# A change to a kernel

A Trainium2 kernel in Tile. Each change is traced through the code before it is run; then its result is given, and at the end why.

## The inputs

From the reference program:

~~~python
D_MODEL = 1024
BATCH = 1
SEQ = 256
DEPTH = 2
GRID_W = 64
CTX_LEN = 256
Q_BLOCK = 128
ROPE_BASE = 10000.0
EPS = 1e-6
DIFF_HEADS = 4
DIFF_HEAD_DIM = 64
DIFF_V_DIM = 2 * DIFF_HEAD_DIM
HYENA_WIDTH = 256
HYENA_ORDER = 2
HYENA_SHORT = 3
FILT_EMB = 33
FILT_HIDDEN = 64
DECAY_TARGET = 1e-2
FAST_DECAY = 0.3
SLOW_DECAY = 1.5
CONF_WIDTH = 256
CONF_KERNEL = 31
MLA_HEADS = 4
MLA_Q_RANK = 256
MLA_KV_RANK = 128
MLA_NOPE = 64
MLA_ROPE = 32
MLA_V = 64
MLA_SCALE = (MLA_NOPE + MLA_ROPE) ** -0.5
N_BRANCH = 4
N_EXPERTS = 16
EC_CAPACITY = 2
EXPERT_HIDDEN = 1024
DIFF_QK_W = DIFF_HEADS * 2 * DIFF_HEAD_DIM
DIFF_V_W = DIFF_HEADS * DIFF_V_DIM
HYENA_PROJ = (HYENA_ORDER + 1) * HYENA_WIDTH
CONF_PROJ = 2 * CONF_WIDTH
GATE_PROJ = N_BRANCH * D_MODEL
IN_SPLITS = (DIFF_QK_W, DIFF_QK_W, DIFF_V_W, HYENA_PROJ, CONF_PROJ, MLA_Q_RANK, MLA_KV_RANK, MLA_ROPE, GATE_PROJ)
BRANCH_WIDTHS = (DIFF_V_W, HYENA_WIDTH, CONF_WIDTH, MLA_HEADS * MLA_V)
~~~

The reference program's inputs, by name, type and shape:

~~~text
x: float32 [1, 256, 1024]
c: float32 [1, 1024]
ctx: float32 [1, 256, 1024]
c_ctx: float32 [1024]
ada_w: float32 [2, 1024, 6144]
ada_b: float32 [2, 6144]
norm_mix_g: float32 [2, 1024]
norm_ffn_g: float32 [2, 1024]
w_in: float32 [2, 1024, 7328]
diff_lambda: float32 [2, 4, 64]
diff_subln_g: float32 [2, 128]
hyena_short_w: float32 [2, 3, 768]
hyena_short_b: float32 [2, 768]
filt_w1: float32 [2, 33, 64]
filt_b1: float32 [2, 64]
filt_freq: float32 [2, 2, 64]
filt_w2: float32 [2, 64, 64]
filt_b2: float32 [2, 64]
filt_w3: float32 [2, 64, 1024]
hyena_skip: float32 [2, 2, 256]
conf_dw_w: float32 [2, 31, 256]
conf_ln_g: float32 [2, 256]
conf_ln_b: float32 [2, 256]
mla_q_norm_g: float32 [2, 256]
mla_kv_norm_g: float32 [2, 128]
mla_w_uq: float32 [2, 256, 384]
mla_w_ukv: float32 [2, 128, 512]
w_branch: float32 [2, 1280, 1024]
w_out: float32 [2, 1024, 1024]
w_router: float32 [2, 1024, 16]
w_exp_in: float32 [2, 16, 1024, 2048]
w_exp_out: float32 [2, 16, 1024, 1024]
final_norm_g: float32 [1024]
~~~

## The kernel

This version passes the check below. Parts that the changes do not touch are left out, as marked.

~~~python
import math
from contextlib import ExitStack
import numpy as np
import concourse.bass as bass
import concourse.tile as tile
from concourse import mybir
from concourse._compat import with_exitstack
F32 = mybir.dt.float32
F32R = mybir.dt.float32r
U32 = mybir.dt.uint32
AF = mybir.ActivationFunctionType
OP = mybir.AluOpType
AX = mybir.AxisListType
D = 1024
KC = 8
SEQ = 256
NT = 512
DEPTH = 2
GRID_W = 64
# ... lines 20 to 23 left out
CAP = 32
TAPS = 31
TWO_PI_HI = 6.28125
TWO_PI_MID = float(np.floor((2 * math.pi - TWO_PI_HI) * 2.0 ** 20) / 2.0 ** 20)
TWO_PI_LO = float(np.float32(2 * math.pi - TWO_PI_HI - TWO_PI_MID))
ROUND = 1.5 * 2.0 ** 23
_COLS = [("g_mix", 8), ("g_ffn", 8), ("short_w", 18), ("short_b", 6), ("conf_w", 2 * TAPS), ("ln_g", 2), ("ln_b", 2),
         ("qn_g", 2), ("kvn_g", 1), ("subln", 1), ("fb1", 1), ("fb2", 1), ("fr1", 1), ("fr2", 1), ("router", 128)]
_COFF, _n = {}, 0
for _k, _w in _COLS:
    _COFF[_k] = (_n, _w)
    _n += _w
NCL = _n
NCOL = DEPTH * NCL + 16
# ... lines 38 to 44 stand in the diff
        o[k] = (n, w)
        n += w
    return o, n
_OA, NTA = _offsets(_TA)
_OB, NTB = _offsets(_TB)
_OC, NTC = _offsets(_TC)
_OD, NTD = _offsets(_TD)
def _rope(rot):
    f = np.float32
    rows = SEQ // GRID_W
    row = np.repeat(np.arange(rows), GRID_W).astype(f)
    col = np.tile(np.arange(GRID_W), rows).astype(f)
    nf = rot // 4
    inv = (f(10000.0) ** (-np.arange(nf, dtype=f) / f(nf))).astype(f)
    ang = np.concatenate([row[:, None] * inv, col[:, None] * inv], axis=-1).astype(f)
    return np.cos(ang).astype(f).T, np.sin(ang).astype(f).T
def _tables():
# ... lines 62 to 71 left out
    cs, sn = _rope(64)
    b["cosd"] = np.tile(cs, (4, 1))
# ... lines 74 to 80 left out
    cs, sn = _rope(32)
    cm, sm = np.ones((128, 256)), np.zeros((128, 256))
    cm[64:80], cm[80:96] = cs, cs
# ... lines 84 to 86 left out
    for i in range(16):
        rm[80 + i, 64 + i] = -1.0
        rm[64 + i, 80 + i] = 1.0
    b["rm"] = rm
    n, n2 = SEQ, 2 * SEQ
    t = np.arange(n)
    f = np.arange(n)
    def chunks(m):
        return m.reshape(2, 128, n).transpose(1, 0, 2).reshape(128, 2 * n)
    ang = 2 * math.pi * ((t[:, None] * f[None, :]) % n2) / n2
# ... lines 97 to 107 stand in the diff
    c["ci"], c["si"] = chunks(ci), chunks(si)
# ... lines 109 to 115 stand in the diff
    z = np.concatenate([tl, np.cos(fr * w), -np.sin(fr * w)], axis=-1).astype(g)
    zt = np.zeros((128, 256))
    zt[:33] = z.T
    d["zt"] = zt
    out = []
    for tab, src in ((_TA, a), (_TB, b), (_TC, c), (_TD, d)):
        out.append(np.concatenate([np.asarray(src[k], np.float32) for k, _ in tab], axis=1))
    return out
_DBG = None
class Ev:
    def __init__(self, t=None):
        self.t = t
class Order:
# ... lines 129 to 131 left out
    def load(self, mb):
        self.dma = max(self.dma, self.t["pe"]) + mb * 2.95
        return self.dma + 2.0
    def run(self, gens):
        live = [[g, 0.0, None, None] for g in gens]
        while live:
            best = None
            for th in live:
                if th[2] is not None:
                    if th[2].t is None:
# ... lines 142 to 146 left out
                if best is None or th[1] < best[1]:
                    best = th
            assert best is not None, [th[0].__name__ for th in live]
# ... lines 150 to 166 left out
def _a(n):
    return 0.19 + n / 1200
def _d(n):
    return 0.07 + n / 960
def _q(n):
    return 0.1 + n / 480
@with_exitstack
def kernel_body(ctx: ExitStack, tc: tile.TileContext, x, ctxt, cols, skip, lamb, fng, ta, tb, tcn, td,
                       fw1, fw2, fw3, ada_w, ada_b, w_in, w_uq, w_ukv, w_branch, w_out, w_ei, w_eo, out):
    nc = tc.nc
    PS = bass.MemoryType.PSUM
    const = ctx.enter_context(tc.tile_pool(name="const", bufs=1))
# ... lines 179 to 187 left out
    def psc():
        return ps("psc", 3)
# ... lines 190 to 200 left out
    def tokens(t):
        return (ctxt if t < 2 else x)[(t % 2) * 128:(t % 2 + 1) * 128, :]
    tat = const.tile([128, NTA], F32, name="tat")
    nc.sync.dma_start(tat, ta)
    def dump(name, ap):
        if _DBG is not None:
            d = nc.dram_tensor("dbg_" + name, list(ap.shape), F32, kind="ExternalOutput").ap()
            _DBG.append("dbg_" + name)
            nc.sync.dma_start(d, ap.bitcast(F32) if ap.dtype == F32R else ap)
    def T(o, t, key):
        a, w = o[key]
# ... lines 212 to 215 left out
    ones = const.tile([128, 128], F32, name="ones")
    nc.vector.memset(ones, 1.0)
    mhalf = const.tile([128, 8], F32, name="mhalf")
    nc.vector.memset(mhalf, -0.5)
    def col(l, key):
        a, w = _COFF[key]
        return colt[:, l * NCL + a:l * NCL + a + w]
    def rsqrt(dst, src, scale):
        n = src.shape[-1]
        t = sm(n, "rsq")
        nc.vector.tensor_scalar(t, src, scale, EPS, op0=OP.mult, op1=OP.add)
        nc.gpsimd.tensor_tensor(dst, t, mhalf[:, :n], op=OP.pow)
# ... lines 228 to 233 left out
    nc.vector.scalar_tensor_tensor(cthv, cthv, 1.0, craw, op0=OP.add, op1=OP.mult)
# ... lines 235 to 244 left out
    nc.vector.tensor_reduce(lsv, lpv, axis=AX.X, op=OP.add)
    nc.scalar.activation(ls, ls, AF.Exp)
    nc.vector.tensor_tensor(lamt, lsv[:, :, 1], lsv[:, :, 0], op=OP.subtract)
    lam_init = [0.8 - 0.6 * math.exp(-0.3 * l) for l in range(DEPTH)]
    for l in range(DEPTH):
        nc.vector.tensor_scalar(lamt[:, l:l + 1], lamt[:, l:l + 1], -lam_init[l], None, op0=OP.add)
    S = Order()
    NT2 = 37
    def normed(t, dst, hrow):
        s2, ss = sm(2, "ss2"), sm(1, "ss")
        for n in range(2):
            nc.scalar.activation(psc(), hrow[:, n * 512:(n + 1) * 512], AF.Square, accum_out=s2[:, n:n + 1])
        nc.vector.tensor_tensor(ss, s2[:, 0:1], s2[:, 1:2], op=OP.add)
        r = sm(1, "rs")
        rsqrt(r, ss, 1.0 / D)
        nc.vector.tensor_scalar(dst, hrow, r, None, op0=OP.mult)
# ... lines 261 to 267 left out
    for l in range(DEPTH):
# ... lines 269 to 272 left out
        TQ = NT - q0
# ... lines 274 to 279 left out
        with ExitStack() as dctx:
# ... lines 281 to 283 left out
            dp = dctx.enter_context(tc.tile_pool(name=f"dense{l}", bufs=1))
            acc = dp.tile([128, KC, TQ], F32, name="acc")
            dctx.enter_context(tc.manual_schedule())
            def t2(name, dt=F32, w=512):
                return dp.tile([128, w], dt, name=name, tag="t2", bufs=NT2)
            def load2(src, name, w=512, parts=128):
                t = t2(name, w=w)
                nc.sync.dma_start(t[:parts], src)
                return t
            def split(hi, lo, src):
                nc.scalar.copy(hi, src)
                nc.vector.tensor_tensor(lo, src, hi.bitcast(F32), op=OP.subtract)
# ... lines 296 to 301 left out
            def modulation(lm, g, ahead, step, after=None):
                m = mods[lm]
                final = lm == DEPTH - 1
                if after is not None:
                    yield after
                ws = []
                def load(k):
                    for j in range(4):
                        c0 = g * 2048 + j * 512
                        ws.append(load2(ada_w[lm, k * 128:(k + 1) * 128, c0:c0 + 512], "aw"))
                    arr.append(S.load(1.0))
                arr = []
                for k in range(ahead):
                    load(k)
# ... lines 316 to 320 left out
                for k0 in range(0, KC, step):
                    yield arr[k0 + step - 1]
                    p = pt()
                    for k in range(k0, k0 + step):
                        for j in range(4):
                            nc.tensor.matmul(p[32 * j:32 * j + 32, :], scol[:, k, :], ws[4 * k + j], start=k == k0,
                                             stop=k == k0 + step - 1, tile_position=(0, 32 * j))
                    nc.vector.tensor_tensor(mg, p, mg if k0 else brow, op=OP.add)
                    e = yield {"pe": 1.0 * step, "dve": _d(512)}
                    for k in range(k0 + ahead, min(k0 + ahead + step, KC)):
                        load(k)
# ... lines 332 to 336 left out
                dst = m["B" if g == 0 else f"c{g}"]
                dv = dst.rearrange("p s (j q) -> p s j q", j=4)
                for s in range(2):
                    nc.vector.tensor_copy(dv[:, s].rearrange("p j q -> p q j"), pv[:, :, :, s])
                if g != 1:
                    gain, src, key = (m["A"], dst[:, :, 8:16], "g_mix") if g == 0 else (m["A2"], dst[:, :, 0:8], "g_ffn")
                    nc.vector.tensor_scalar(gain, src, 1.0, None, op0=OP.add)
                    nc.vector.tensor_tensor(gain, gain, col(lm, key)[:, None, :].to_broadcast([128, 2, KC]), op=OP.mult)
                e = yield {"pe": 0.5, "dve": 0.6}
                rows = []
                if g == 1:
                    yield df_done
                    for s in (1,) if final else (0, 1):
                        m2[s] = [t2("r2") for _ in range(2)]
                        rows += [(j, (selc, sell)[s], m2[s][j], 0.5) for j in range(2)]
                elif g == 2:
                    rows = [(2 + j, sell if final else sels, m["r5"][:, j * 512:(j + 1) * 512], 1.0) for j in range(2)]
                for j, sel, dst, scale in rows:
                    p = pt()
                    nc.tensor.matmul(p, sel[32 * j:32 * j + 32, :], mg[32 * j:32 * j + 32, :], start=True, stop=True,
                                     tile_position=(32 * j, 0))
                    nc.scalar.activation(dst, p, AF.Copy, scale=scale)
# ... lines 359 to 444 stand in the diff
                else:
                    done.t = e + 1.0
            u_ev = Ev()
            def tokens_in():
                xt = []
                for t in range(4):
                    halves = []
# ... lines 452 to 458 stand in the diff
                if l == 0:
                    yield arr
                xn = []
                for t in range(4):
                    s2, ss = sm(2, "ss2"), sm(1, "ss")
                    for n in range(2):
                        nc.scalar.activation(psc(), xt[t][n], AF.Square, accum_out=s2[:, n:n + 1])
                    nc.vector.tensor_tensor(ss, s2[:, 0:1], s2[:, 1:2], op=OP.add)
                    r = sm(1, "rs")
                    rsqrt(r, ss, 1.0 / D)
                    xs = xt[t] if l == 0 else [t2("xn") for _ in range(2)]
                    for n in range(2):
                        nc.vector.tensor_scalar(xs[n], xt[t][n], r, None, op0=OP.mult)
                    xn.append(xs)
                    e = yield {"act": 1.2, "dve": 0.2, "pool": 0.2}
                    e = yield {"dve": 0.7}
                yield e
                yield mods[l]["ev"][0]
                for k in range(KC):
                    p = pt()
                    for t in range(4):
                        nc.tensor.transpose(p[:, t * 128:(t + 1) * 128], xn[t][k // 4][:, (k % 4) * 128:(k % 4 + 1) * 128], ident)
                    u = t2("u")
                    for s in range(2):
                        nc.vector.tensor_scalar(u[:, s * 256:(s + 1) * 256], p[:, s * 256:(s + 1) * 256], modA[:, s, k:k + 1],
                                                modB[:, s, k:k + 1], op0=OP.mult, op1=OP.add)
                    nc.scalar.copy(uh[:, k, :], u)
                    (nc.vector if k % 2 else nc.gpsimd).tensor_tensor(ul[:, k, :], u, uh[:, k, :].bitcast(F32), op=OP.subtract)
                    e = yield {"pe": 0.5, "dve": 0.8, "act": 0.5, ("dve" if k % 2 else "pool"): 0.8}
                u_ev.t = e
            uu = [(uh[:, k, :], ul[:, k, :]) for k in range(KC)]
            ac = [None] * KC
            acc_ev = [Ev() for _ in range(KC)]
# ... lines 492 to 494 left out
            def stream(items):
                parts = {}
                raws, arr = {}, {}
                def load(j):
                    if j < len(items):
                        w = rt("wi")
                        src, c0 = items[j][0]
                        nc.sync.dma_start(w.rearrange("p (k c) -> p k c", k=KC),
                                          src.rearrange("(k p) c -> p k c", p=128)[:, :, c0:c0 + 256])
                        raws[j] = w.rearrange("p (k c) -> p k c", k=KC)
                        arr[j] = S.load(1.0)
                def cut(j, i):
                    hi, lo = (dp.tile([128, 1024], F32R, name=n, tag="wq", bufs=6) for n in ("wh", "wl"))
                    if items[j][1] == "t":
                        v = [x.rearrange("p (k c) -> p k c", k=KC) for x in (hi, lo)]
                        src = raws[j][:, :, i * 128:(i + 1) * 128]
                    else:
                        v = [x.rearrange("p (k c) -> p k c", k=4) for x in (hi, lo)]
                        src = raws[j][:, 4 * i:4 * i + 4, :]
                    split(v[0], v[1], src)
                    parts[j, i] = v
                CUT = {"act": _a(1024), "dve": _d(1024)}
                for j in range(RING):
                    load(j)
                yield arr[0]
# ... lines 520 to 523 left out
                for j, (src, kind, units, fn, evs) in enumerate(items):
                    nxt = [(j + 1, 0), (j + 1, 1)] if j + 1 < len(items) else []
                    if nxt and arr[j + 1] > S.t["pe"]:
                        yield arr[j + 1]
                    if kind == "t":
                        for m in range(2):
                            (wh, wl) = parts[j, m]
                            t0, tn = units
                            if fn is gate_out:
                                n = 0
                                while tg_n[0] >= TGMAX:
                                    yield S.t["pe"] + 1.0
# ... lines 536 to 549 left out
                            del parts[j, m]
                    else:
                        if fn is out_proj and j == len(items) - 4:
# ... lines 553 to 555 left out
                        lhs = ac if fn is out_proj else uu
                        p = None
                        for n, t in enumerate(units):
# ... lines 559 to 561 left out
                            tt = slice(t * 128, (t + 1) * 128)
                            if fn is out_proj:
                                tt = slice(t * 128 - q0, (t + 1) * 128 - q0)
                            mm3(pv, [(lhs[k][0][:, tt], lhs[k][1][:, tt], parts[j, k // 4][0][:, k % 4, :],
                                      parts[j, k // 4][1][:, k % 4, :]) for k in range(KC)])
# ... lines 567 to 572 left out
                        del parts[j, 0], parts[j, 1]
# ... lines 574 to 577 left out
                    load(j + RING)
            def gate_out(p, ev):
# ... lines 580 to 582 left out
                return {"act": _a(TQ)}
            def out_proj(p, evs, t):
                cc = slice(evs[1] * 256, evs[1] * 256 + 256)
                o = t2("yo", w=256)
                nc.vector.tensor_tensor(o, p, m2[t // 2][evs[1] // 2][:, (evs[1] % 2) * 256:(evs[1] % 2 + 1) * 256], op=OP.mult)
                nc.gpsimd.tensor_tensor(h[:, t, cc], h[:, t, cc], o, op=OP.add)
                return {"dve": _d(256), "pool": _q(256)}
            acc_n = [0] * KC
            def branch(i, os, k0, ready):
                nk = len(os)
                yield ready
                ws, arr = {}, {}
                def load(d2):
                    if d2 < 4:
                        ws[d2] = []
                        for k in range(0, nk, 2):
                            w = t2("wbr")
                            nc.sync.dma_start(w.rearrange("p (k c) -> p k c", k=2),
                                              w_branch[l, (k0 + k) * 128:(k0 + k + 2) * 128].rearrange("(k p) c -> p k c", p=128)
                                              [:, :, d2 * 256:(d2 + 1) * 256])
                            ws[d2].append(w)
                        arr[d2] = S.load(nk * 0.125)
                load(0)
                for d2 in range(4):
                    yield tg_ev[i, 2 * d2]
                    yield arr[d2]
                    bs = []
                    for w in ws.pop(d2):
# ... lines 611 to 613 left out
                        e = yield {"act": _a(512), "dve": _d(512)}
                    yield e
                    for m in range(2):
                        kd = d2 * 2 + m
                        yield tg_ev[i, kd]
                        if m:
                            load(d2 + 1)
# ... lines 621 to 623 left out
                        a = acc[:, kd, :]
# ... lines 625 to 627 left out
                        if acc_n[kd] == 1:
                            nc.vector.scalar_tensor_tensor(a, g, 1.0, p[:, :TQ], op0=OP.add, op1=OP.mult)
                            yield {"pe": nk * 3 * TQ * 0.00042, "dve": _d(TQ)}
                        else:
                            nc.vector.scalar_tensor_tensor(g, g, 1.0, p[:, :TQ], op0=OP.add, op1=OP.mult)
                            nc.gpsimd.tensor_tensor(a, a, g, op=OP.add)
                            e = yield {"pe": nk * 3 * TQ * 0.00042, "dve": _d(TQ), "pool": _q(TQ)}
                        if acc_n[kd] == 4:
                            ac[kd] = t2("ah", F32R, TQ), t2("al", F32R, TQ)
                            split(ac[kd][0], ac[kd][1], a)
                            acc_ev[kd].t = yield {"act": _a(TQ), "dve": _d(TQ)}
            def split_out(src):
                hi, lo = t2("oh", F32R, TQ), t2("ol", F32R, TQ)
                nc.scalar.copy(hi, src)
                nc.gpsimd.tensor_tensor(lo, src, hi.bitcast(F32), op=OP.subtract)
# ... lines 643 to 645 left out
            hy_done, k_ev = Ev(), Ev()
            o_hy, ks = [None] * 2, []
            sw, sb_ = col(l, "short_w"), col(l, "short_b")
            def short_conv(p, ev):
# ... lines 650 to 654 left out
                nc.vector.scalar_tensor_tensor(yv[:, :, 1:], zv[:, :, :255], sw[:, 3 * c:3 * c + 1], yv[:, :, 1:],
                                               op0=OP.mult, op1=OP.add)
                nc.vector.scalar_tensor_tensor(yv[:, :, :255], zv[:, :, 1:], sw[:, 3 * c + 2:3 * c + 3], yv[:, :, :255],
                                               op0=OP.mult, op1=OP.add)
                return {"act": _a(TQ), "dve": 2 * _d(TQ)}
            def hyena():
                yield hy_ev[4][0]
                ct = [load2(tcn[:, i * 512:(i + 1) * 512], "ct") for i in range(4)]
                S.load(1.0)
                cf, sf, ci, si = (c.rearrange("p (a f) -> p a f", a=2) for c in ct)
                if last:
                    for i in range(5):
                        ks.append(load2(kdram[i], "ks"))
                    k_ev.t = S.load(1.25)
                MF = 4 * 2.04 * 0.5 * F
                def to_tokens(c0, name):
                    r = []
                    for b in range(2):
                        p = pt()
                        for s in range(ns):
                            for c in range(2):
                                nc.tensor.transpose(p[:, s * 256 + c * 128:s * 256 + (c + 1) * 128],
                                                    hy_y[c0 + c][:, s * 256 + b * 128:s * 256 + (b + 1) * 128], ident)
# ... lines 678 to 692 left out
                for o in range(2):
                    yr, yi = [], []
                    for fc in range(2):
                        f0 = slice(fc * 128, (fc + 1) * 128)
                        pr, pi = psc(), psc()
# ... lines 698 to 864 left out
            def mla():
# ... lines 866 to 869 left out
                arr = S.load(1.0)
# ... lines 871 to 894 left out
                for hd in range(4):
                    p = psc()
                    nc.tensor.matmul(p[:64, :], wukv[:, hd * 128:hd * 128 + 64], kvT, start=True, stop=True)
                    nc.scalar.copy(km[hd][:64, :], p[:64, :])
                    nc.gpsimd.tensor_copy(km[hd][R3, :], krT[R3, :])
                    e = yield {"pe": 0.86, "act": _a(512), "pool": 0.8}
                mvt = [t2("mv") for _ in range(2)]
                wv_v = wukv.rearrange("p (h c) -> p h c", h=4)[:, :, 64:]
                for t in range(4):
                    p = psc()
                    nc.tensor.matmul(p[:, :256].rearrange("p (h c) -> p h c", h=4), kvT[:, t * 128:(t + 1) * 128], wv_v,
                                     start=True, stop=True)
                    nc.scalar.copy(mvt[t // 2][:, (t % 2) * 256:(t % 2 + 1) * 256], p[:, :256])
                    yield {"pe": 0.43, "act": _a(256)}
# ... lines 909 to 911 left out
                for c in range(2):
# ... lines 913 to 916 left out
                    nc.scalar.activation(o, p[:, :TQ], AF.Copy, scale=col(l, "qn_g")[:, c:c + 1])
                    cqT.append(o)
                    e = yield {"pe": 0.5 * F, "act": _a(TQ)}
                cq_n.clear()
                yield e
                qm = [t2("qm", w=TQ) for _ in range(4)]
                for hd in range(4):
                    p = psc()
                    for c in range(2):
                        nc.tensor.matmul(p[:96, :TQ], wuq[c][:, hd * 96:(hd + 1) * 96], cqT[c], start=c == 0, stop=c == 1)
                    nc.scalar.copy(qm[hd][:96, :], p[:96, :TQ])
                    e = yield {"pe": 1.72 * F, "act": _a(TQ)}
# ... lines 929 to 938 left out
                for i in range(len(units) + 1):
                    if i < len(units):
                        s, qc, nk, hd = units[i]
                        oc = slice(qc - q0, qc - q0 + 128)
# ... lines 943 to 948 left out
                    if i > 0:
                        s, qc, nk, hd = units[i - 1]
                        oc = slice(qc - q0, qc - q0 + 128)
# ... lines 952 to 965 left out
                        nc.vector.tensor_tensor(o.rearrange("p (h c) -> p h c", h=4),
                                                po[:, :256].rearrange("p (h c) -> p h c", h=4),
                                                rr_[:, :, None].to_broadcast([128, 4, 64]), op=OP.mult)
                        yield (yield {"pe": nk / 128 * 0.08, "dve": _d(256)})
# ... lines 970 to 973 left out
                        for c in range(2):
                            pv = p[:, c * 128:(c + 1) * 128]
                            hi, lo = o_ml[c]
                            nc.scalar.copy(hi[:, oc], pv)
                            nc.vector.tensor_tensor(lo[:, oc], pv, hi[:, oc].bitcast(F32), op=OP.subtract)
                        end = yield {"pe": 0.25, "act": 2 * _a(128), "dve": 2 * _d(128)}
                yield end
                ml_done.t = end
            kd, qd, vd = ([t2(n, w=w) for _ in range(4)] if False else [None] * 4 for n, w in (("kd", 512), ("qd", TQ), ("vd", 512)))
# ... lines 983 to 988 left out
            def qk_out(p, ev):
                which, i = ev[1]
                tn = NT if which == "k" else TQ
                dst = t2("qk", w=tn)
                (kd if which == "k" else qd)[i] = dst
                nc.scalar.copy(dst, p)
                return {"act": _a(tn)}
            def v_out(p, evs, t):
                if evs[1] == 0:
                    vd[t] = t2("vd")
                nc.scalar.copy(vd[t][:, evs[1] * 256:(evs[1] + 1) * 256], p)
                return {"act": _a(256)}
            def rope(which):
                evs, xs, o0 = (dk_ev, kd, 256) if which == "k" else (dq_ev, qd, 256 - q0)
                yield evs[0][0]
                if not rope_tab:
                    rope_tab.extend(load2(tb[:, _OB[k][0]:_OB[k][0] + _OB[k][1]], k, _OB[k][1]) for k in ("cosd", "sind", "rd"))
                    yield S.load(0.35)
                cosd, sind, rd = rope_tab
                for i in range(4):
                    yield evs[i][0]
                    v = xs[i][:, o0:]
                    p = psc()
# ... lines 1012 to 1015 left out
                    nc.gpsimd.tensor_tensor(v, v, t, op=OP.add)
                    rope_end[which] = yield {"pe": 0.43, "dve": _d(256), "pool": 2 * _q(256)}
# ... lines 1018 to 1020 left out
            nc.vector.tensor_scalar(gsub, col(l, "subln"), 1.0 - lam_init[l], None, op0=OP.mult)
            def diff():
# ... lines 1023 to 1030 left out
                for i in range(len(units) + 1):
                    if i < len(units):
                        s, qc, nk, hd = units[i]
                        oc = slice(qc - q0, qc - q0 + 128)
                        es = []
                        for c in range(2):
                            hs_ = slice(64 * c, 64 * c + 64)
# ... lines 1038 to 1045 left out
                        nc.vector.scalar_tensor_tensor(e0, e0, r0, e1, op0=OP.mult, op1=OP.add)
                        end = yield {"dve": 0.1 + _d(nk) * 1.6}
# ... lines 1048 to 1052 left out
                    if i > 0:
                        s, qc, nk, hd = units[i - 1]
                        oc = slice(qc - q0, qc - q0 + 128)
# ... lines 1056 to 1071 left out
                        nc.vector.tensor_reduce(ss, ov, axis=AX.X, op=OP.add)
                        r = sm(4, "rsd")
                        rsqrt(r, ss, 1.0 / 128)
                        e = yield {"pe": nk / 128 * 0.21, "act": _a(512), "dve": _d(512) + 0.1, "pool": 0.3}
                        yield e
                        nc.vector.tensor_tensor(ov, po.rearrange("p (h c) -> p h c", h=4),
                                                r[:, :, None].to_broadcast([128, 4, 128]), op=OP.mult)
                        yield (yield {"dve": _d(512)})
# ... lines 1080 to 1082 left out
                        for hh in range(4):
# ... lines 1084 to 1086 left out
                            nc.vector.scalar_tensor_tensor(lo[:, oc], pv, gsub, hi[:, oc].bitcast(F32),
                                                           op0=OP.mult, op1=OP.subtract)
                        end = yield {"pe": 0.5, "act": 4 * _a(128), "dve": 4 * _d(128)}
# ... lines 1090 to 1095 left out
            def qt(c0, fn, evs, t0, tn):
                return ((wl_, c0), "t", (t0, tn), fn, evs)
# ... lines 1098 to 1104 left out
            for b in range(2):
                items.append(qt(O_DQ + b * 256, qk_out, dq_ev[2 * b:2 * b + 2], q0, TQ))
            for b in range(2):
                items.append(((wl_, O_DV + b * 256), "n", range(4), v_out, dv_ev[b]))
            items += gates(2) + gates(3) + gates(0)
            items += [((w_out[l], n * 256), "n", tchunks, out_proj, [Ev(), n]) for n in range(4)]
            def residual():
                yield hy_done
                for t in range(4):
                    nc.sync.dma_start(h[:, t, :], tokens(t))
            gens = []
# ... lines 1116 to 1122 stand in the diff
                     branch(1, o_hy, 4, hy_done), branch(2, o_cf, 6, cf_done), branch(3, o_ml, 8, ml_done),
                     branch(0, o_df, 0, df_done)]
            def later():
                yield from modulation(l, 2, 1, 1, hy_done)
                if not last:
                    yield from modulation(l + 1, 0, 1, 1)
# ... lines 1129 to 1135 stand in the diff
            mp = mctx.enter_context(tc.tile_pool(name=f"moe{l}", bufs=1))
            nrow = ns * NE
            xn = mp.tile([128, 4, D], F32, name="xn2")
            for t in tchunks:
                normed(t, xn[:, t, :], h[:, t, :])
            hot = mp.tile([128, 2, ns, NE * CAP], F32, name="hot")
            ic = mp.tile([128, 2, ns * 4], F32, name="ic")
            with tc.tile_pool(name=f"route{l}", bufs=1) as rp:
                u2 = rp.tile([128, KC, TQ], F32, name="u2")
                for k in range(KC):
# ... lines 1146 to 1148 left out
                    for i, s in enumerate(streams):
                        nc.vector.tensor_scalar(u2[:, k, i * 256:(i + 1) * 256], p[:, i * 256:(i + 1) * 256], modA2[:, s, k:k + 1],
                                                modc1[:, s, 8 + k:9 + k], op0=OP.mult, op1=OP.add)
                rw = col(l, "router").rearrange("p (k e) -> p k e", e=NE)
                pl = psc()
# ... lines 1154 to 1161 left out
                nc.vector.tensor_reduce(mx, plv, axis=AX.X, op=OP.max)
                aff = rp.tile([128, nlt * NE], F32, name="aff")
                affv = aff.rearrange("p (o e) -> p o e", e=NE)
                nc.vector.tensor_tensor(affv, plv, mx[:, :, None].to_broadcast([128, nlt, NE]), op=OP.subtract)
                nc.scalar.activation(aff, aff, AF.Exp)
                rsm = rp.tile([128, nlt], F32, name="rsm")
                nc.vector.tensor_reduce(rsm, affv, axis=AX.X, op=OP.add)
                nc.vector.reciprocal(rsm, rsm)
                nc.vector.tensor_tensor(affv, affv, rsm[:, :, None].to_broadcast([128, nlt, NE]), op=OP.mult)
# ... lines 1171 to 1185 left out
                for j, v in enumerate((idxf, vals)):
                    vm = rp.tile([nrow, 4, CAP], F32, name=f"vm{j}")
                    nc.vector.tensor_tensor(vm, v[:, None, :].to_broadcast([nrow, 4, CAP]),
                                            e4m[:nrow, :, None].to_broadcast([nrow, 4, CAP]), op=OP.mult)
                    p = psc()
                    nc.tensor.matmul(p[:, :ns * 4], vm.rearrange("p a c -> p (a c)"), sel8[:nrow, :ns * 4], start=True, stop=True)
                    nc.vector.tensor_scalar(ic[:, j, :], p[:, :ns * 4], 0.5 if j else 1.0, None, op0=OP.mult)
                im = rp.tile([nrow, nrow, CAP], F32, name="im")
                nc.vector.tensor_tensor(im, idxf[:, None, :].to_broadcast([nrow, nrow, CAP]),
                                        ident[:nrow, :nrow, None].to_broadcast([nrow, nrow, CAP]), op=OP.mult)
                for s in range(ns):
                    p = psc()
                    nc.tensor.matmul(p, ones[:nrow, :], im[:, s * NE:(s + 1) * NE, :].rearrange("p a c -> p (a c)"),
# ... lines 1199 to 1201 left out
            M = ns * CAP
            xp = mctx.enter_context(tc.tile_pool(name=f"exp{l}", bufs=1))
            NCOLT = 128 // M
            for eg in range(4):
                xe = xp.tile([128, KC, 4, M], F32, name="xe", tag="xe", bufs=2)
                for i, s in enumerate(streams):
                    for k4 in range(2):
# ... lines 1209 to 1214 left out
                        for kk in range(4):
                            k = k4 * 4 + kk
                            nc.vector.tensor_scalar(xe[:, k, :, i * CAP:(i + 1) * CAP],
                                                    p[:, kk * 128:(kk + 1) * 128].rearrange("p (e c) -> p e c", e=4),
                                                    modA2[:, s, k:k + 1], modc1[:, s, 8 + k:9 + k], op0=OP.mult, op1=OP.add)
                ye = [xp.tile([128, D], F32, name=f"ye{i}", tag=f"ye{i}", bufs=2) for i in range(ns)]
                for e4 in range(4):
# ... lines 1222 to 1233 left out
                    if ns == 2:
                        pg, pu = pm(), pm()
                        for k in range(KC):
                            for o, dst in ((0, pg), (1024, pu)):
                                for j in range(NCOLT):
                                    nc.tensor.matmul(dst[j * M:(j + 1) * M, :], xe[:, k, e4, :],
                                                     wi[k][:, o + j * FW:o + (j + 1) * FW], start=k == 0, stop=k == KC - 1,
                                                     tile_position=(0, j * M))
                    else:
                        p = pm()
                        pg, pu = p[:, :256], p[:, 256:]
                        for k in range(KC):
                            wv = wi[k].rearrange("p (a f) -> p a f", a=2)
                            for j in range(NCOLT):
                                nc.tensor.matmul(p[j * M:(j + 1) * M, :].rearrange("p (a f) -> p a f", a=2), xe[:, k, e4, :],
                                                 wv[:, :, j * FW:(j + 1) * FW], start=k == 0, stop=k == KC - 1,
                                                 tile_position=(0, j * M))
                    a = xp.tile([128, FW], F32, name="ea", tag="ea", bufs=2)
                    nc.scalar.activation(a, pg, AF.Tanh, scale=0.5)
                    nc.vector.scalar_tensor_tensor(a, a, 1.0, pg, op0=OP.add, op1=OP.mult)
# ... lines 1254 to 1258 left out
                    nc.scalar.copy(aT, p[:, :FW])
                    py = psc()
                    n = 0
                    for q in range(NCOLT):
                        for c in range(FW // 128):
                            f = q * (FW // 128) + c
                            for j in range(NCOLT):
                                nc.tensor.matmul(py[j * M:(j + 1) * M, :FW], aT[:, c * 128 + q * M:c * 128 + (q + 1) * M],
                                                 wo[f // 2][:, f % 2, j * FW:(j + 1) * FW], start=n == 0, stop=n == 7,
                                                 tile_position=(0, j * M))
# ... lines 1269 to 1274 left out
                for i, s in enumerate(streams):
# ... lines 1276 to 1278 left out
                    for b in range(2):
                        for n in range(2):
                            p = psc()
                            nc.tensor.matmul(p, ot[:, b * 128:(b + 1) * 128], ye[i][:, n * 512:(n + 1) * 512],
                                             start=True, stop=True)
                            hv = h[:, s * 2 + b, n * 512:(n + 1) * 512]
                            nc.vector.tensor_tensor(hv, hv, p, op=OP.add)
    dump("hf", h)
# ... lines 1287 to 1289 left out
        for t in range(2):
            o = fpool.tile([128, D], F32, name="of", tag="of", bufs=2)
            normed(t, o, h[:, 2 + t, :])
            nc.vector.tensor_tensor(o, o, gr, op=OP.mult)
            nc.sync.dma_start(out[t * 128:(t + 1) * 128, :], o)
_INS = ["x", "ctxt", "cols", "skip", "lamb", "fng", "ta", "tb", "tc", "td", "fw1", "fw2", "fw3", "ada_w", "ada_b", "w_in",
        "w_uq", "w_ukv", "w_branch", "w_out", "w_ei", "w_eo"]
_OUTS = [((SEQ, D), "float32")]
def _chunk(a, n):
    return a.reshape(a.shape[0], n, 128).transpose(2, 0, 1)
# ... lines 1300 to 1308 stand in the diff
        "g_ffn": _chunk(i["norm_ffn_g"], 8),
        "short_w": i["hyena_short_w"].reshape(L, 3, 6, 128).transpose(3, 0, 2, 1).reshape(128, L, 18),
        "short_b": _chunk(i["hyena_short_b"], 6),
        "conf_w": i["conf_dw_w"].reshape(L, TAPS, 2, 128).transpose(3, 0, 2, 1).reshape(128, L, 2 * TAPS),
        "ln_g": _chunk(i["conf_ln_g"], 2),
        "ln_b": _chunk(i["conf_ln_b"], 2),
# ... lines 1315 to 1324 stand in the diff
    cc = np.stack([i["c_ctx"].reshape(8, 128), i["c"].reshape(8, 128)], axis=-1).transpose(1, 0, 2).reshape(128, 16)
    ta, tb, tcn, td = _tables()
    return {
        "x": i["x"].reshape(SEQ, D), "ctxt": i["ctx"].reshape(SEQ, D),
        "cols": np.concatenate([cols, cc], axis=1), "skip": i["hyena_skip"].reshape(L, 512),
        "lamb": i["diff_lambda"].reshape(L, 256), "fng": i["final_norm_g"], "ta": ta, "tb": tb, "tc": tcn, "td": td,
        "fw1": i["filt_w1"], "fw2": i["filt_w2"], "fw3": i["filt_w3"], "ada_w": i["ada_w"], "ada_b": i["ada_b"],
        "w_in": i["w_in"], "w_uq": i["mla_w_uq"], "w_ukv": i["mla_w_ukv"], "w_branch": i["w_branch"], "w_out": i["w_out"],
        "w_ei": i["w_exp_in"], "w_eo": i["w_exp_out"],
    }
def kernel(**inputs):
# ... lines 1336 to 1342 left out
    for name in _INS:
        a = np.ascontiguousarray(laid[name])
        arrays[f"in_{name}_dram"] = a
        args.append(nc.dram_tensor(f"in_{name}_dram", a.shape, _mybir.dt.from_np(a.dtype), kind="ExternalInput").ap())
    for i, (shape, dtype) in enumerate(_OUTS):
        dt = _mybir.dt.from_np(np.dtype(dtype))
        args.append(nc.dram_tensor(f"out_{i}_dram", shape, dt, kind="ExternalOutput").ap())
# ... lines 1350 to 1353 left out
~~~

## The check

Each version is built for the chip and then run in the instruction-level simulator with its race detector on. The run must end, and the outputs must be finite and agree with the reference within bounds. A version can fail by a data race, a semaphore race, a deadlock, NaN or inf, wrong values, a read of memory that it has not written, or a refusal by the build. The simulator fills memory that was never written with NaN and refuses most reads of bytes that still belong to an earlier tile. Tile gives a tile its slot at its first write; tiles of one tag take their slots in the order in which the code first writes them, while other ready work may be reordered; a deadlock over slots is found when the kernel is built. The race detector takes semaphore waits and drains, with what follows from them, as order. Queue order serves between TensorE's matmuls and transposes, except in the row-tile case below; on another engine it does not order a compute instruction's write after an earlier compute instruction's read, whatever the distance. It also counts as data races, when nothing orders them, two engines on one PSUM bank and 32-partition quadrant, reads included; two matmuls from different row tiles of one tiling mode into one bank and quadrant; and two Pool instructions in which different Q7 cores both read or both write the same 16 partitions, the cores being counted from each operand's start partition. A wait on an engine's compute instruction covers its earlier compute instructions. Most reads of SBUF or PSUM bytes last written under another tensor's name are refused, padding included.

## Change 1, to the kernel above

~~~diff
--- before.py
+++ after.py
@@ -38,7 +38,7 @@
 _TA = [("ident", 128), ("selc", 128), ("sell", 128), ("sels", 128), ("e4", 4), ("sel8", 8), ("iotar", 256), ("iotac", 2)]
 _TB = [("cosd", 256), ("sind", 256), ("rd", 128), ("cosm", 256), ("sinm", 256), ("rm", 96)]
 _TC = [("cf", 512), ("sf", 512), ("ci", 512), ("si", 512)]
-_TD = [("cb", 512), ("sb", 512), ("decay", 512), ("zt", 256)]
+_TD = [("dec0", 512), ("dec1", 512), ("zt", 256)]
 def _offsets(t):
     o, n = {}, 0
     for k, w in t:
@@ -97,11 +97,6 @@
     cf, sf = np.cos(ang), -np.sin(ang)
     sf[:, 0] = (-1.0) ** t
     c["cf"], c["sf"] = chunks(cf), chunks(sf)
-    angb = 2 * math.pi * (((t[:, None] + 1) * f[None, :]) % n2) / n2
-    cb, sb = np.cos(angb), np.sin(angb)
-    sb[:, 0] = (-1.0) ** (t + 1)
-    cb[n - 1], sb[n - 1] = 0.0, 0.0
-    d["cb"], d["sb"] = chunks(cb), chunks(sb)
     ci, si = np.cos(ang.T) * (2.0 / n2), -np.sin(ang.T) * (2.0 / n2)
     ci[0] = 1.0 / n2
     si[0] = ((-1.0) ** t) / n2
@@ -109,7 +104,9 @@
     g = np.float32
     tl = np.linspace(0.0, 1.0, n, dtype=g)[:, None]
     deltas = np.abs(np.linspace(math.log(1e-2) / 1.5, math.log(1e-2) / 0.3, 256, dtype=g))
-    d["decay"] = chunks(np.exp(-tl * deltas[None, :]).astype(g))
+    dec = np.exp(-tl * deltas[None, :]).astype(g)
+    for q in range(2):
+        d[f"dec{q}"] = np.concatenate([dec, np.roll(dec, 1, axis=0)], axis=1)[q * 128:(q + 1) * 128]
     bands = 16
     w = (g(2.0 * math.pi / n) * np.arange(n, dtype=g))[:, None]
     fr = np.linspace(1e-4, bands - 1, bands, dtype=g)[None, :]
@@ -359,86 +356,100 @@
                     e = yield {"pe": 0.86, "act": _a(512)}
                     yield e
                 m["ev"][g].t = e
-            def filters(lf, kt, done, after=None):
-                if after is not None:
-                    yield after
-                c0 = _OD["zt"][0]
-                zt = load2(td[:, c0:c0 + 256], "zt", 256)
-                w1 = load2(fw1[lf], "w1", 64, 33)
-                w2 = load2(fw2[lf], "w2", 64, 64)
-                w3 = [load2(fw3[lf, :, q * 512:(q + 1) * 512], "w3", parts=64) for q in range(2)]
+            ftab = {}
+            def filters(lf, kt, done):
+                fw, w3 = t2("fw"), t2("w3")
+                nc.sync.dma_start(fw[:33, 0:64], fw1[lf])
+                for q in range(2):
+                    nc.sync.dma_start(fw[:64, 64 + 64 * q:128 + 64 * q], fw2[lf])
+                    nc.sync.dma_start(w3[64 * q:64 * q + 64, :], fw3[lf, :, q * 512:(q + 1) * 512])
                 def table(src, off, key):
                     a, w = off[key]
-                    return load2(src[:, a:a + w], key).rearrange("p (a f) -> p a f", a=2)
-                decay = table(td, _OD, "decay")
-                arr = S.load(0.8)
-                cf, sf, cb, sb = table(tcn, _OC, "cf"), table(tcn, _OC, "sf"), table(td, _OD, "cb"), table(td, _OD, "sb")
+                    return load2(src[:, a:a + w], key, w)
+                if not ftab:
+                    ftab["zt"] = table(td, _OD, "zt")
+                    arr = S.load(0.5)
+                    ftab["dec"] = [table(td, _OD, k) for k in ("dec0", "dec1")]
+                    ftab["cs"] = [table(tcn, _OC, k).rearrange("p (a f) -> p a f", a=2) for k in ("cf", "sf")]
+                    S.load(1.0)
+                else:
+                    arr = S.load(0.3)
                 skr = t2("skr")
                 nc.sync.dma_start(skr, bass.AP(tensor=skip.tensor, offset=skip.offset + lf * 512, ap=[[0, 128], [1, 512]]))
-                S.load(1.25)
+                S.load(0.25)
                 yield arr
-                def sin_layer(w, rhs, b, fr, name):
+                def sin_layer(w, rhs, b, fr, dst):
+                    n = dst.shape[0]
                     p = psc()
-                    nc.tensor.matmul(p[:64, :256], w, rhs, start=True, stop=True)
-                    a, k = t2(name, w=256)[:64], t2("sink", w=256)[:64]
-                    nc.vector.tensor_scalar(a, p[:64, :256], b[:64], fr[:64], op0=OP.add, op1=OP.mult)
-                    nc.vector.tensor_scalar(k, a, 1.0 / (2 * math.pi), ROUND, op0=OP.mult, op1=OP.add)
+                    nc.tensor.matmul(p[:n, :256], w, rhs, start=True, stop=True)
+                    k = t2("sink", w=256)[:n]
+                    nc.vector.tensor_scalar(dst, p[:n, :256], b[:n], fr[:n], op0=OP.add, op1=OP.mult)
+                    nc.vector.tensor_scalar(k, dst, 1.0 / (2 * math.pi), ROUND, op0=OP.mult, op1=OP.add)
                     nc.vector.tensor_scalar(k, k, ROUND, None, op0=OP.subtract)
                     for c in (TWO_PI_HI, TWO_PI_MID, TWO_PI_LO):
-                        nc.vector.scalar_tensor_tensor(a, k, -c, a, op0=OP.mult, op1=OP.add)
-                    nc.vector.tensor_scalar(a, a, 3.1415925, -3.1415925, op0=OP.min, op1=OP.max)
-                    nc.scalar.activation(a, a, AF.Sin)
-                    return a
-                h1 = sin_layer(w1[:33, :], zt[:33, :], col(lf, "fb1"), col(lf, "fr1"), "h1")
+                        nc.vector.scalar_tensor_tensor(dst, k, -c, dst, op0=OP.mult, op1=OP.add)
+                    nc.vector.tensor_scalar(dst, dst, 3.1415925, -3.1415925, op0=OP.min, op1=OP.max)
+                    nc.scalar.activation(dst, dst, AF.Sin)
+                h1, h2 = t2("h1", w=256)[:64], t2("h2", w=257)
+                sin_layer(fw[:33, :64], ftab["zt"][:33, :], col(lf, "fb1"), col(lf, "fr1"), h1)
                 yield (yield {"pe": 0.5, "dve": 3.0, "act": 1.8})
-                h2 = sin_layer(w2[:64, :], h1, col(lf, "fb2"), col(lf, "fr2"), "h2")
-                yield (yield {"pe": 0.5, "dve": 3.0, "act": 0.5})
-                kt = kt or [t2("kt") for _ in range(5)]
-                hf = [t2("hf") for _ in range(4)]
-                ab = [t2("ab") for _ in range(4)]
+                sin_layer(fw[:64, 64:192], h1, col(lf, "fb2"), col(lf, "fr2"), h2[:, 1:257])
+                nc.scalar.copy(h2[:, 0:1], h2[:, 256:257])
+                yield (yield {"pe": 0.5, "dve": 3.0, "act": 0.7})
+                hf, ab = ([[t2(n) for _ in range(2)] for _ in range(2)] for n in ("hf", "ab"))
                 for t in range(2):
-                    for q in range(2):
-                        p = psc()
-                        nc.tensor.matmul(p, h2[:, t * 128:(t + 1) * 128], w3[q][:64], start=True, stop=True)
-                        nc.vector.tensor_tensor(hf[2 * t + q].rearrange("p (a c) -> p a c", a=2),
-                                                p.rearrange("p (a c) -> p a c", a=2),
-                                                decay[:, t, None, :].to_broadcast([128, 2, 256]), op=OP.mult)
-                        nc.scalar.activation(ab[2 * t + q], hf[2 * t + q], AF.Abs)
-                        e = yield {"pe": 0.86, "dve": _d(512), "act": _a(512)}
+                    pp = [psc(), psc()]
+                    for d in range(2):
+                        c0 = 1 - d + t * 128
+                        for o in range(2):
+                            r = slice(64 * o, 64 * o + 64)
+                            nc.tensor.matmul(pp[o][:, d * 256:(d + 1) * 256], h2[r, c0:c0 + 128], w3[r, d * 256:(d + 1) * 256],
+                                             start=True, stop=True, tile_position=(64 * o, 0))
+                    for o in range(2):
+                        nc.vector.tensor_tensor(hf[t][o], pp[o], ftab["dec"][t], op=OP.mult)
+                        nc.scalar.activation(ab[t][o], hf[t][o], AF.Abs)
+                    e = yield {"pe": 0.9, "dve": 2 * _d(512), "act": 2 * _a(512)}
                 yield e
-                rs = [t2("rs") for _ in range(2)]
-                for q in range(2):
+                for o in range(2):
+                    nc.gpsimd.memset(hf[0][o][0:1, 256:], 0.0)
+                for o in range(2):
                     p = psc()
                     for t in range(2):
-                        nc.tensor.matmul(p, ones, ab[2 * t + q], start=t == 0, stop=t == 1)
-                    nc.vector.reciprocal(rs[q], p)
+                        nc.tensor.matmul(p, ones, ab[t][o], start=t == 0, stop=t == 1)
+                    rs = t2("rs")
+                    nc.vector.reciprocal(rs, p)
                     for t in range(2):
-                        nc.gpsimd.tensor_tensor(hf[2 * t + q], hf[2 * t + q], rs[q], op=OP.mult)
-                    e = yield {"pe": 1.72, "dve": _d(512), "pool": 2 * _q(512)}
-                yield e
-                hv = [x.rearrange("p (d c) -> p d c", d=2) for x in hf]
+                        nc.gpsimd.tensor_tensor(hf[t][o], hf[t][o], rs, op=OP.mult)
+                    e = yield {"pe": 1.72, "dve": 3.3, "pool": 2 * _q(512)}
+                even, odd = ([t2(n) for _ in range(2)] for n in ("even", "odd"))
+                for t in range(2):
+                    for o in range(2):
+                        c, f, g = slice(o * 256, (o + 1) * 256), hf[t][o][:, :256], hf[t][o][:, 256:]
+                        nc.vector.tensor_tensor(even[t][:, c], f, g, op=OP.add)
+                        nc.gpsimd.tensor_tensor(odd[t][:, c], f, g, op=OP.subtract)
+                yield (yield {"dve": 2 * _d(512), "pool": 2 * _q(512)})
+                if kt is None:
+                    kt = [t2("kt") for _ in range(5)]
+                cf, sf = ftab["cs"]
+                pn = psc()
+                for t in range(2):
+                    nc.tensor.matmul(pn[0:1, :], sf[:, t, 0:1], even[t], start=t == 0, stop=t == 1)
                 for im in range(2):
                     for fc in range(2):
-                        f0 = slice(fc * 128, (fc + 1) * 128)
                         p = psc()
-                        tabs = (sf, sb) if im else (cf, cb)
-                        for o in range(2):
-                            i = 0
-                            for dr in range(2):
-                                for t in range(2):
-                                    nc.tensor.matmul(p[:, o * 256:(o + 1) * 256], tabs[dr][:, t, f0], hv[2 * t + o][:, dr, :],
-                                                     start=i == 0, stop=i == 3)
-                                    i += 1
+                        for t in range(2):
+                            nc.tensor.matmul(p, (sf if im else cf)[:, t, fc * 128:(fc + 1) * 128], (odd if im else even)[t],
+                                             start=t == 0, stop=t == 1)
                         if im == 0:
                             nc.vector.tensor_tensor(kt[fc], p, skr, op=OP.add)
                             if fc == 0:
                                 nc.gpsimd.tensor_copy(kt[4], kt[0])
+                                nc.vector.tensor_tensor(kt[4][0:1, :], pn[0:1, :], skr[0:1, :], op=OP.add)
                         else:
                             nc.scalar.copy(kt[2 + fc], p)
                             if fc == 0:
-                                nc.vector.tensor_tensor(kt[4][0:1, :], p[0:1, :], skr[0:1, :], op=OP.add)
                                 nc.vector.memset(kt[2][0:1, :], 0.0)
-                        e = yield {"pe": 3.45, "dve": _d(512)}
+                        e = yield {"pe": 1.72, "dve": _d(512)}
                 if done is None:
                     for i in range(5):
                         nc.sync.dma_start(kdram[i], kt[i])
@@ -452,7 +463,8 @@
                     for n in range(2):
                         hs = h[:, t, n * 512:(n + 1) * 512]
                         if l == 0:
-                            hs = load2(tokens(t)[:, n * 512:(n + 1) * 512], "xt")
+                            hs = acc[:, 2 * t + n, :]
+                            nc.sync.dma_start(hs, tokens(t)[:, n * 512:(n + 1) * 512])
                         halves.append(hs)
                     xt.append(halves)
                     arr = S.load(0.5) if l == 0 else 0.0
@@ -1116,7 +1128,7 @@
             if l == 0:
                 hs = h.rearrange("p t (a c) -> p (t a) c", a=2)
                 ks.extend(hs[:, i, :] for i in range(5))
-                gens += [tokens_in(), filters(0, ks, k_ev), modulation(0, 0, 4, 2)]
+                gens += [tokens_in(), filters(0, ks, k_ev), filters(1, None, None), modulation(0, 0, 4, 2)]
             else:
                 gens += [tokens_in()]
             gens += [hyena(), mla(), rope("k"), rope("q"), diff(),
@@ -1129,7 +1141,7 @@
                 yield from modulation(l, 1, 1, 1)
             gens += [later(), conformer(), stream(items)]
             if l == 0:
-                gens += [filters(1, None, None, hy_done), residual()]
+                gens += [residual()]
             S.run(gens)
         dump(f"h{l}", h)
         with ExitStack() as mctx:
@@ -1300,9 +1312,10 @@
 def _layout(i):
     L = DEPTH
     f = np.float32
-    def pad64(a):
+    def twice64(a):
         o = np.zeros((128, L, 1), f)
         o[:64, :, 0] = a.T
+        o[64:] = o[:64]
         return o
     parts = {
         "g_mix": _chunk(i["norm_mix_g"], 8),
@@ -1315,10 +1328,10 @@
         "qn_g": _chunk(i["mla_q_norm_g"], 2),
         "kvn_g": _chunk(i["mla_kv_norm_g"], 1),
         "subln": _chunk(i["diff_subln_g"], 1),
-        "fb1": pad64(i["filt_b1"]),
-        "fb2": pad64(i["filt_b2"]),
-        "fr1": pad64(i["filt_freq"][:, 0]),
-        "fr2": pad64(i["filt_freq"][:, 1]),
+        "fb1": twice64(i["filt_b1"]),
+        "fb2": twice64(i["filt_b2"]),
+        "fr1": twice64(i["filt_freq"][:, 0]),
+        "fr2": twice64(i["filt_freq"][:, 1]),
         "router": i["w_router"].reshape(L, 8, 128, NE).transpose(2, 0, 1, 3).reshape(128, L, 128),
     }
     cols = np.concatenate([parts[k] for k, _ in _COLS], axis=2).reshape(128, L * NCL)
~~~

### Trace

1. Hunks, in order.
- `_TD`: `cb`, `sb`, `decay` give way to `dec0`, `dec1` (512 each) and `zt`; NTD goes from 1792 to 1280.
- Tables: `cb`/`sb` removed; `dec{q}` is `[dec | roll(dec,1)]`, rows q*128 onward, shape [128,512].
- `filters`: rewritten. New `t2` tiles `fw`, `w3`, `h2` (257 wide), `even`, `odd`; shared `ftab`; row-tiled matmuls into `pp[0..1]`; Pool memsets; `pn` held on tag `psc` (3 slots).
- `tokens_in`: layer 0 tokens land in `acc[:, 2*t+n, :]`.
- `gens`: `filters(1, None, None)` moves to the front, without `after`.
- `_layout`: biases and frequencies repeated on partitions 64..127.

2. Loads. `fw[:33,0:64]` takes fw1; `fw[:64,64:128]` and `fw[:64,128:192]` take fw2. `w3[0:64]` takes fw3 columns 0..511, `w3[64:128]` columns 512..1023. Reads are `fw[:33,:64]`, `fw[:64,64:192]` and `w3[r, d*256:(d+1)*256]`, all inside those bytes. `ftab` is filled by whichever generator starts first, before its `yield arr`, so the other finds all three keys.

3. Second sine layer. lhsT is [64,128], rhs `h1` [64,256], output `p[:128,:256]`. Partitions 64..127 repeat 0..63 because fw2 is loaded twice and `twice64` supplies `b[:128]`, `fr[:128]`. `dst = h2[:,1:257]`; `h2[:,0:1]` gets column 256, time 255. Offsets are element-aligned. Every VectorE two-input op (`k`, `dst`) starts at partition 0.

4. Row-tiled matmuls. `c0 = 1-d+t*128`: t=0 gives 1 and 0; t=1 gives 129 and 128, and 129+128 = 257 equals the width. Do two row tiles share a bank? o=0 (tile (0,0)) writes only `pp[0]`, o=1 (tile (64,0)) only `pp[1]`; `pp = [psc(), psc()]` are two live tiles, so two banks. At t=1 a slot may pass from row tile 64 to row tile 0; the new write waits for the release, which follows the VectorE read `tensor_tensor(hf[t][o], pp[o], ...)`, itself waiting on the earlier matmuls. lhsT and rhs both start at 64*o, matching `tile_position`.

5. Two `start=True` matmuls in one bank (d=0 columns 0..255, d=1 columns 256..511). The Trainium skill, "PSUM — Partial Sum Buffer", states that the first-matmul flag clears written-bits and leaves data. Each is a single matmul with `stop=True`, so the d=0 data survives and is read whole.

6. Values. For d=0, row n is time n with `dec[n]`. For d=1, row n is time n-1 with `roll(dec)[n] = dec[n-1]`; row 0 is time 255 with `dec[255]`. The old `cb` put backward tap t at lag t+1, zeroed tap 255 in the spectrum, and kept it in the abs sum. The new code computes `ab` from all rows, then zeroes `hf[0][o][0:1,256:]`; that Pool write follows the ScalarE Abs read through Tile's tracked dependency. With g[n] = b[n-1], g[0] = 0: real part cf·(f+g) equals the old cf·f + cb·b. Imaginary part sf·(f-g) = -sin·f + sin·g equals sf·f + sb·b. The Nyquist row is (-1)^n·(f+g), matching `sb[:,0] = (-1)**(t+1)`; `pn` uses `even`. Row 0 of `kt[2]` holds (-1)^n·odd and is cleared by the memset. Columns stay o*256+c, matching `skr`.

7. Pool neighbours. Two memsets on partition 0 of different tiles, then `tensor_tensor` over 128 partitions, all from start partition 0: core 0 handles partitions 0..15 in each, so no different core meets the same partitions. The `odd` ops and `tensor_copy(kt[4], kt[0])` also start at 0. No Pool operand is in PSUM: `rs`, `hf`, `odd`, `kt` are SBUF. `kt[4][0:1]` takes one PSUM input (`pn`) and one SBUF input.

8. `psc` slots, 3. `pn` is first written before the `im` loop and last read at im=0, fc=0, all before the first `yield` there. It needs `pn` plus one `p`: 2 slots. `pp` holds 2 with no yield between write and read. Could the other filter generator hold a `psc` tile across a yield? In `filters` each `p` is written and read inside one segment. `psc()` in `tokens_in` is a write-only Square output. No cycle arises on `psc` from these lines.

9. `acc` as token staging. At l=0, `h[:, t, :]` holds four token tiles; `acc` is [128, 8, TQ] and index 2t+n runs 0..7. The source is 512 wide, so TQ must be 512; `q0` is set in lines left out, while `2*t+n` against `KC` fits. Tokens are normalised in place (`xs = xt[t]`), transposed, and only later overwritten by `branch` at `acc_n[kd] == 1`, which writes without reading `a`. Those writes depend on gates, hence on `uu`, hence on the transposes.

10. `t2` slots, `NT2 = 37`, now with both filter generators early. Persistent: zt, dec0, dec1, cf, sf = 5 shared. Each generator loads fw, w3, skr = 3, so 6. `modulation(0,0,4,2)` loads 4×4 = 16 `aw`, plus `brow`/`mg` if those are `t2` (lines left out). Start: 27 to 29, tokens none. Old start: 8 tokens, 11 filter tiles, 16 `aw` = 35, before any `brow`/`mg`. Sine stage: h1, h2, sink add up to 3 each, 33 to 35; fw, h1, zt free after the second layer. The hf/ab stage holds per generator w3, skr, h2, then 8 tiles: at t=1's end w3 and h2 free, leaving 9 each. Both together at peak: 2×11 + dec 2 + cs 2 = 26, with only 11 left for `aw`.

11. Is that a cycle? `aw` tiles k0..k0+1 free once their matmuls run, and reloads at `load(k)` follow in code order. Modulation trip k0=0 waits for `arr[1]`, trip 2 for `arr[3]`; after each, 8 free and 8 reload, so 16 stay resident until k0=4, then 8, then 0. On the modelled clock, tokens cost 2 MB (5.9), filters 1.75 + 0.55 MB (6.8), so `arr[0]` is about 17.6, `arr[1]` 20.6, `arr[3]` 26.5. Filter 0 starts at 5.9+1.5+2 = 9.4, filter 1 at about 13.9. Each sine layer costs about 5, so filter 0 reaches hf near 19 and filter 1 near 25. At about 20: aw 16, shared 4 or 5, filter 0 11, filter 1 about 5: 36 to 37. At filter 1's hf stage: aw 16, shared 4, filter 0 with skr, hf 4, ab or even/odd 4 = 9, filter 1 from 3 rising to 11: 32 rising to 40. Above 37, a first write waits for a release whose reader is issued later under `manual_schedule`. The exact interleaving is in `Order.run`, lines left out; the ties and engine clocks could shift this, but `aw` stays at 16 until trip k0=4.

12. Weighing. Indices, banks, written bytes and the spectrum algebra close. The open place is the `t2` tag: step 11 counts up to 40 live tiles against 37, with releasing readers later in the fixed order. That would be found at build, before any run. The count rests on estimated timing, so a pass remains possible; the forecast is a slot deadlock.

Verdict before the run: it deadlocks (chance of passing: 42 in 100).

### Result

The version passed the check.

## Why change 1 passed

A near version failed with a data race:

~~~text
PsumBankConflict: PSUM bank conflict (core 0): PE WRITE(psc_346) and the earlier PE WRITE(psc_346) both use PSUM bank 0, partitions 0-31, and nothing orders them: the earlier instruction is PE instruction #13 and engine PE is only synchronized with PE instructions through #3. PSUM collision: two Tensor Engine matmuls from different row tiles (stationary operands at SBUF partitions 0 and 64, tiling mode 64x128) write the same PSUM bank quadrant (partitions 0-127 and 0-127) without ordering. The PE array runs different row tiles of one tiling mode concurrently; on trn2 this is NRT error 1004 (PSUM_COLLISION) at 4 or more fp32 columns per matmul and silently wrong sums at 1-2 columns.
[cut]
~~~

From that version to this one (the hunks that bear on the fault; 2 others are left out):

~~~diff
--- before.py
+++ after.py
@@ -106,5 +106,6 @@
     deltas = np.abs(np.linspace(math.log(1e-2) / 1.5, math.log(1e-2) / 0.3, 256, dtype=g))
     dec = np.exp(-tl * deltas[None, :]).astype(g)
-    d["decf"], d["decb"] = chunks(dec), chunks(np.roll(dec, 1, axis=0))
+    for q in range(2):
+        d[f"dec{q}"] = np.concatenate([dec, np.roll(dec, 1, axis=0)], axis=1)[q * 128:(q + 1) * 128]
     bands = 16
     w = (g(2.0 * math.pi / n) * np.arange(n, dtype=g))[:, None]
@@ -396,35 +397,35 @@
                 nc.scalar.copy(h2[:, 0:1], h2[:, 256:257])
                 yield (yield {"pe": 0.5, "dve": 3.0, "act": 0.7})
-                hf = [[t2("hf") for _ in range(2)] for _ in range(2)]
-                ab = [[t2("ab") for _ in range(2)] for _ in range(2)]
-                for d in range(2):
-                    for t in range(2):
-                        p = psc()
+                hf, ab = ([[t2(n) for _ in range(2)] for _ in range(2)] for n in ("hf", "ab"))
+                for t in range(2):
+                    pp = [psc(), psc()]
+                    for d in range(2):
                         c0 = 1 - d + t * 128
                         for o in range(2):
                             r = slice(64 * o, 64 * o + 64)
-                            nc.tensor.matmul(p[:, o * 256:(o + 1) * 256], h2[r, c0:c0 + 128], w3[r, d * 256:(d + 1) * 256],
+                            nc.tensor.matmul(pp[o][:, d * 256:(d + 1) * 256], h2[r, c0:c0 + 128], w3[r, d * 256:(d + 1) * 256],
                                              start=True, stop=True, tile_position=(64 * o, 0))
-                        nc.vector.tensor_tensor(hf[d][t].rearrange("p (a c) -> p a c", a=2),
-                                                p.rearrange("p (a c) -> p a c", a=2),
-                                                ftab["dec"][d][:, t, None, :].to_broadcast([128, 2, 256]), op=OP.mult)
-                        nc.scalar.activation(ab[d][t], hf[d][t], AF.Abs)
-                        e = yield {"pe": 0.5, "dve": _d(512), "act": _a(512)}
+                    for o in range(2):
+                        nc.vector.tensor_tensor(hf[t][o], pp[o], ftab["dec"][t], op=OP.mult)
+                        nc.scalar.activation(ab[t][o], hf[t][o], AF.Abs)
+                    e = yield {"pe": 0.9, "dve": 2 * _d(512), "act": 2 * _a(512)}
                 yield e
-                nc.gpsimd.memset(hf[1][0][0:1, :], 0.0)
-                for d in range(2):
+                for o in range(2):
+                    nc.gpsimd.memset(hf[0][o][0:1, 256:], 0.0)
+                for o in range(2):
                     p = psc()
                     for t in range(2):
-                        nc.tensor.matmul(p, ones, ab[d][t], start=t == 0, stop=t == 1)
+                        nc.tensor.matmul(p, ones, ab[t][o], start=t == 0, stop=t == 1)
                     rs = t2("rs")
                     nc.vector.reciprocal(rs, p)
                     for t in range(2):
-                        nc.gpsimd.tensor_tensor(hf[d][t], hf[d][t], rs, op=OP.mult)
+                        nc.gpsimd.tensor_tensor(hf[t][o], hf[t][o], rs, op=OP.mult)
                     e = yield {"pe": 1.72, "dve": 3.3, "pool": 2 * _q(512)}
-                even = [t2("even") for _ in range(2)]
-                odd = [hf[1][t] for t in range(2)]
+                even, odd = ([t2(n) for _ in range(2)] for n in ("even", "odd"))
                 for t in range(2):
-                    nc.vector.tensor_tensor(even[t], hf[0][t], hf[1][t], op=OP.add)
-                    nc.gpsimd.tensor_tensor(odd[t], hf[0][t], hf[1][t], op=OP.subtract)
+                    for o in range(2):
+                        c, f, g = slice(o * 256, (o + 1) * 256), hf[t][o][:, :256], hf[t][o][:, 256:]
+                        nc.vector.tensor_tensor(even[t][:, c], f, g, op=OP.add)
+                        nc.gpsimd.tensor_tensor(odd[t][:, c], f, g, op=OP.subtract)
                 yield (yield {"dve": 2 * _d(512), "pool": 2 * _q(512)})
                 if kt is None:
~~~

The place most open to failure was the set of row-tiled matmuls in `filters`, issued with `tile_position=(64 * o, 0)`. The deciding rule is in the message: matmuls from different row tiles of one tiling mode run concurrently, so TensorE queue order does not order their writes into one PSUM bank and quadrant. The Trainium skill, "PSUM — Partial Sum Buffer", agrees: software must keep row tiles apart on a bank.

The near version took one `p = psc()` per (d, t) and wrote `p[:, o * 256:(o + 1) * 256]`. The o=0 matmul (stationary operand at partition 0) and the o=1 matmul (partition 64) thus wrote disjoint columns of the same tile. The message matches: both writes name `psc_346`, bank 0, stationary partitions 0 and 64, mode 64x128; #13 is likely the o=0 matmul.

This version allocates `pp = [psc(), psc()]` and writes `pp[o][:, d * 256:(d + 1) * 256]`. Each live tile has its own bank, and each bank receives one row tile only; d=0 and d=1 share a row tile, where queue order serves. A reused slot waits for its release, after the VectorE read of `pp[o]`. The columns now run by direction, which `dec{q}` = `[dec | roll(dec, 1)]` matches. The chip was not run.

The trace in hindsight. Step 11 went wrong and step 12 built the forecast on it. The count "32 rising to 40" set 16 `aw` tiles beside both filter peaks using a clock guessed from `S.load`, while conceding that the interleaving lay in `Order.run`, lines left out. It also assumed "a release whose reader is issued later" without naming one waiting write and the reader it blocks; no cycle was ever written down. The build found no deadlock at `NT2 = 37`. The printed lines gave only an estimate, and steps 2 to 9 had closed every printed risk, step 4 the real one, so the forecast should have been a pass.

Step 10 counts the old filter tiles correctly: zt, w1, w2, two w3, decay, cf, sf, cb, sb and skr make 11, which stands, but "2×11 + dec 2 + cs 2 = 26" overcounts: `w3` and `h2` are last read by the t=1 matmuls, which the code issues before the first writes of `hf[1]` and `ab[1]`, so a generator needs 9 slots at that stage, not 11; step 11's 40 carries the same 11. Step 9 misstates `h`: at l=0 it first holds the five `ks` filter tiles (`ks.extend(hs[:, i, :] for i in range(5))`) and takes the tokens only in `residual()`, after `hy_done`; its argument about `acc` is unaffected. Steps 4 to 7 stand.

To carry over. When a change issues matmuls of one tiling mode with different row values in `tile_position`, check that each row tile writes its own live PSUM tile, or that a wait or an explicit drain orders them; disjoint columns of one bank and quadrant still collide. Forecast a slot deadlock only with a named write waiting on a named later reader, not from a tile count on an estimated clock.
